# A change to a kernel

A Trainium2 kernel in Tile. Each change is traced through the code before it is run; then its result is given, and at the end why.

## The inputs

From the reference program:

~~~python
D_MODEL = 2048
BATCH = 1
SEQ = 256
DEPTH = 2
DEC_BATCH = 8
DEC_SEQ = 8
PAST_LEN = 1024
PAGE_SIZE = 128
H_A = 4
DK_A = 128
DV_A = 256
W_A = H_A * DV_A
RET_CHUNK = 128
ROPE_BASE = 10000.0
N_POOL_GROUPS = 4
W_B = 1024
GW_B = W_B // N_POOL_GROUPS
POOL_WINDOWS = (2, 4, 8, 16)
POOL_BUF = 15
H_C = 16
KV_C = 4
G_C = H_C // KV_C
HD_C = 64
W_C = H_C * HD_C
WINDOW = 128
ATT_BLOCK = 128
NUM_BUCKETS = 32
MAX_DISTANCE = 128
SPLITS = (H_A * DK_A, H_A * DK_A, W_A, W_A,
          W_B, W_B,
          H_C * HD_C, KV_C * HD_C, KV_C * HD_C, W_C,
          D_MODEL, D_MODEL, D_MODEL)
N_IN = 13824
LN_EPS = 1e-5
RMS_EPS = 1e-6
kernel_name = 'hybrid_retention_pool_swa_deepnorm_step'
_drawn_inputs = setup_inputs
def setup_inputs(seed: int = 0) -> dict:
    key = jax.random.key(seed)
    ks = jax.random.split(key, 20)
    beta = (8.0 * DEPTH) ** -0.25
    nrm = lambda k, shape: jax.random.normal(k, shape, dtype=jnp.float32)
    win = min(WINDOW, PAST_LEN)
    return {
        'x_prompt': nrm(ks[0], (BATCH, SEQ, D_MODEL)),
        'x_sample': nrm(ks[1], (DEC_BATCH, DEC_SEQ, D_MODEL)),
        'state_ret': nrm(ks[2], (DEPTH, DEC_BATCH, H_A, DK_A, DV_A)),
        'cache_win_k': nrm(ks[3], (DEPTH, DEC_BATCH, win, KV_C, HD_C)),
        'cache_win_v': nrm(ks[4], (DEPTH, DEC_BATCH, win, KV_C, HD_C)),
        'state_pool': nrm(ks[5], (DEPTH, DEC_BATCH, POOL_BUF, W_B)),
        'w_in': nrm(ks[6], (DEPTH, D_MODEL, N_IN)) * D_MODEL ** -0.5,
        'w_ret_o': nrm(ks[7], (DEPTH, W_A, D_MODEL)) * (W_A ** -0.5 * beta),
        'w_pool_map': nrm(ks[8], (DEPTH, N_POOL_GROUPS, GW_B, GW_B)) * GW_B ** -0.5,
        'pool_scale': 1.0 + 0.1 * nrm(ks[9], (DEPTH, W_B)),
        'w_pool_o': nrm(ks[10], (DEPTH, W_B, D_MODEL)) * (W_B ** -0.5 * beta),
        'attn_sinks': 0.5 * nrm(ks[11], (DEPTH, H_C)),
        'w_att_o': nrm(ks[12], (DEPTH, W_C, D_MODEL)) * (W_C ** -0.5 * beta),
        'w_out': nrm(ks[13], (DEPTH, D_MODEL, D_MODEL)) * (D_MODEL ** -0.5 * beta),
        'ln_g': 1.0 + 0.02 * nrm(ks[14], (DEPTH, D_MODEL)),
        'ln_b': 0.02 * nrm(ks[15], (DEPTH, D_MODEL)),
        'rel_bias': 0.5 * nrm(ks[16], (NUM_BUCKETS, H_C)),
    }
def setup_inputs(seed=0):
    import zlib
    import numpy as np
    out = dict(_drawn_inputs(seed))
    spreads = {}
    factors = {'pool_scale': 7.844, 'attn_sinks': 27.709, 'w_att_o': 3.17, 'rel_bias': 8.0}
    for name, (base, spread) in spreads.items():
        noise = np.random.default_rng([zlib.crc32(name.encode()), seed]).standard_normal(out[name].shape)
        drawn = base * np.exp(spread * noise) if base else spread * noise
        out[name] = __import__('jax').numpy.asarray(drawn.astype(out[name].dtype))
    for name, factor in factors.items():
        out[name] = (out[name] * factor).astype(out[name].dtype)
    return out
~~~

## The kernel

This version passes the check below. Parts that the changes do not touch are left out, as marked.

~~~python
import math
from collections import deque
from contextlib import ExitStack
import numpy as np
import concourse.bass as bass
import concourse.tile as tile
from concourse import mybir
from concourse.masks import make_identity
F32 = mybir.dt.float32
F32R = mybir.dt.float32r
AF = mybir.ActivationFunctionType
ALU = mybir.AluOpType
AX = mybir.AxisListType
D = 2048
DEPTH = 2
NP = 256
NB, NT = 8, 8
T = NP + NB * NT
PAST = 1024
HA, DK, DV = 4, 128, 256
# ... lines 21 to 23 left out
HW = POOL_BUF + NT
EXTW = EXT + NB * HW
BUCKET_START = list(range(17)) + [19, 21, 24, 27, 31, 35, 40, 46, 52, 59, 67, 77, 87, 99, 113]
NEG = -3.0e38
ROW = 128 * 384
ALPHA = (2.0 * DEPTH) ** 0.25
LN_EPS, RMS_EPS = 1e-5, 1e-6
SPLITS = (512, 512, 1024, 1024, 1024, 1024, 1024, 256, 256, 1024, 2048, 2048, 2048)
NAMES = ("qa", "ka", "va", "ga", "ub", "gb", "qc", "kc", "vc", "gc", "ma", "mb", "mc")
OFF = dict(zip(NAMES, np.concatenate([[0], np.cumsum(SPLITS)[:-1]]).tolist()))
CH = 8
def att_rows(t):
    p, g = divmod(t, 4)
    lo, hi = (2 * p) * 4 + g, (2 * p + 1) * 4 + g
    return np.concatenate([np.arange(lo * 64, lo * 64 + 64), np.arange(hi * 64, hi * 64 + 64)])
# ... lines 39 to 46 stand in the diff
        if i >= 3 and i % 2:
            g += [[("pm", i - 3)], [("pm", i - 2)]]
    g.append([("qa", 0)])
    g += [[("pm", 6)], [("pm", 7)]]
    for h in range(HA):
# ... lines 52 to 62 stand in the diff
    return g
def layer_blocks():
    out = []
    for grp in layer_groups():
        for k in range(n_k(grp[0][0])):
            out += [(kind, i, k) for kind, i in grp]
    return out
NBLK = len(layer_blocks())
NCHUNK = DEPTH * NBLK // CH
assert NBLK % CH == 0
class Job:
    __slots__ = ("kind", "i", "ps", "left")
    def __init__(self, kind, i):
        self.kind, self.i, self.ps, self.left = kind, i, None, n_k(kind)
class Step:
    def __init__(self, ctx, tc, io):
# ... lines 79 to 95 stand in the diff
        return self.mp.tile(shape, dt, tag="m", name=name)
    def s(self, n, name="s"):
        return self.sp.tile([128, n], F32, tag="s", name=name)
    def p(self, shape, name="p"):
        return self.pp.tile(shape, F32, tag="p", name=name)
    def const(self, name, shape, src=None, eng=None):
        t = self.cp.tile(shape, F32, tag=name, name=name)
# ... lines 103 to 112 stand in the diff
            t = self.raw.pop(c)
            h = self.hp.tile([128, CH, 128], F32R, tag="h", name="h")
            lo = self.lp.tile([128, CH, 128], F32R, tag="l", name="l")
            self.nc.scalar.activation(out=h, in_=t, func=AF.Copy)
            self.nc.vector.tensor_tensor(out=lo, in0=t, in1=h[:].bitcast(F32), op=ALU.subtract)
            self.H[c], self.L[c] = h, lo
    def copy(self, out, in_):
        self.nc.scalar.activation(out=out, in_=in_, func=AF.Copy)
    def tt(self, out, a, b, op, eng=None):
        (eng or self.nc.vector).tensor_tensor(out=out, in0=a, in1=b, op=op)
    def stt(self, out, a, s, b, op0, op1):
        self.nc.vector.scalar_tensor_tensor(out=out, in0=a, scalar=s, in1=b, op0=op0, op1=op1)
    def ts(self, out, a, s1, s2=None, op0=ALU.mult, op1=ALU.add):
        if s2 is None:
            self.nc.vector.tensor_scalar(out=out, in0=a, scalar1=s1, scalar2=None, op0=op0)
        else:
            self.nc.vector.tensor_scalar(out=out, in0=a, scalar1=s1, scalar2=s2, op0=op0, op1=op1)
    def mm(self, out, lhsT, rhs, start=True, stop=True):
        self.nc.tensor.matmul(out, lhsT=lhsT, rhs=rhs, start=start, stop=stop)
    def add_mm(self, out, lhsT, rhs):
        self.nc.tensor.matmul(out, lhsT=lhsT, rhs=rhs, start=False, stop=True, skip_group_check=True)
    def tr(self, out, in_):
        n = in_.shape[0]
        self.nc.tensor.transpose(out, in_, self.ident[:n, :n])
    def hl(self, h, lo, src):
        self.copy(h, src)
        self.tt(lo, src, h.bitcast(F32), ALU.subtract)
    def rsqrt(self, src, scale, eps_col, shape):
        v = self.m(shape, name="rs_v")
        y = self.m(shape, name="rs_y")
        t = self.m(shape, name="rs_t")
        self.ts(v, src, scale, eps_col, ALU.mult, ALU.add)
        self.nc.scalar.activation(out=t, in_=v, func=AF.Sqrt)
        self.nc.vector.reciprocal(out=y, in_=t)
        self.nc.scalar.activation(out=t, in_=y, func=AF.Square)
        self.tt(t, t, v, ALU.mult)
        self.ts(t, t, -0.5, 1.5)
        self.tt(y, y, t, ALU.mult)
        return y
    def bg(self, lane, gen):
        self.lanes[lane].append(gen)
    def step(self, lane):
        q = self.lanes[lane]
        while q:
            try:
                next(q[0])
                return True
            except StopIteration:
# ... lines 161 to 167 stand in the diff
            pass
    def setup(self):
        nc, io = self.nc, self.io
        self.ident = self.const("ident", [128, 128])
        make_identity(nc, self.ident[:])
        self.ones = self.const("ones", [128, 128])
        nc.vector.memset(self.ones, 1.0)
# ... lines 175 to 191 stand in the diff
            b = (BUCKET_START + [128])[n + 1] - 1
            nc.vector.tensor_copy(
                out=zt[:, 255 - b:256 - a],
                in_=rb[:, 31 - n:32 - n].to_broadcast([16, b - a + 1]),
            )
# ... lines 197 to 202 stand in the diff
            row = 4 * kv * ROW
            for b4 in range(4):
# ... lines 205 to 210 stand in the diff
        self.kdec = self.const("kdec", [128, HA], io["c_kdec"])
        self.kdecS = self.const("kdecS", [128, HA, NT], io["c_kdecs"])
        self.cnt = self.const("cnt", [128, 4, 16], io["c_cnt"])
# ... lines 214 to 230 stand in the diff
            self.begin_layer()
            for grp in layer_groups():
                jobs = [Job(kind, i) for kind, i in grp]
                self.before(jobs[0].kind, jobs[0].i)
                for k in range(n_k(grp[0][0])):
# ... lines 236 to 249 stand in the diff
                            pos = 0
                            self.H.pop(c)
                            self.L.pop(c)
                            c += 1
                            self.pump()
        for lane in self.lanes:
            self.drain(lane)
# ... lines 257 to 264 stand in the diff
        self.mm(job.ps, h, rh, first, False)
        self.mm(job.ps, h, rl, False, False)
        self.mm(job.ps, lo, rh, False, last)
        job.left -= 1
        if last:
            getattr(self, "done_" + job.kind)(job.i, job.ps)
    def part(self, pair, k):
        return pair[0][k // 4][:, k % 4, :], pair[1][k // 4][:, k % 4, :]
    def pair(self, n, name):
        return (
            [self.g([128, 4, T], F32R, name=f"{name}h{i}") for i in range(n)],
            [self.g([128, 4, T], F32R, name=f"{name}l{i}") for i in range(n)],
        )
    def rhs(self, job, k):
        kind = job.kind
        if kind in ("ya", "yb", "yc"):
            return self.part(self.gated[kind[1]], k)
        if kind == "pm":
# ... lines 283 to 287 left out
    def begin_layer(self):
        l, zs = self.l, getattr(self, "z", None)
        self.gated, self.pt, self.acc, self.sig = {}, {}, None, {}
# ... lines 291 to 293 left out
        self.att = {}
        self.ret = {}
        self.preB = None
        self.oA = None
    def need_x(self, k):
        while self.xk <= k:
            try:
                next(self.x_gen)
            except StopIteration:
                pass
            self.xk += 1
    def x_from_input(self):
        self.x = ([], [])
        for k in range(16):
            if k % 4 == 0:
                self.x[0].append(self.g([128, 4, T], F32R, name=f"xh{k}"))
                self.x[1].append(self.g([128, 4, T], F32R, name=f"xl{k}"))
            h, lo = self.part(self.x, k)
# ... lines 312 to 326 stand in the diff
        if kind == "wo" and i == 0:
            self.z = [self.g([128, 4, T], name=f"z{n}") for n in range(4)]
    def rotary(self, ps, dst, scale):
        sw = self.m([128, T], name="sw")
        t = self.m([128, T], name="rt")
        self.copy(sw[0:64, :], ps[64:128, :])
        self.copy(sw[64:128, :], ps[0:64, :])
        if scale is None:
            self.tt(t, ps, self.rot[:, 0, :], ALU.mult)
            self.tt(sw, sw, self.rot[:, 1, :], ALU.mult)
        else:
            self.stt(t, ps, scale, self.rot[:, 0, :], ALU.mult, ALU.mult)
            self.stt(sw, sw, scale, self.rot[:, 1, :], ALU.mult, ALU.mult)
        self.tt(dst, t, sw, ALU.add)
    def done_qa(self, h, ps):
        nc = self.nc
# ... lines 343 to 351 stand in the diff
        qs = q[:, 256:T].rearrange("p (b t) -> p b t", b=NB)
# ... lines 353 to 363 stand in the diff
        kp = r["a2"][:, 2, :].rearrange("p (b r t) -> p b r t", b=NB, t=NT)
        nc.vector.tensor_copy(out=kp[:, :, 0:3, :], in_=ks.unsqueeze(2).to_broadcast([128, NB, 3, NT]))
        kd = self.m([128, NB, NT], name="kd")
        self.tt(kd, ks, self.kdecS[:, h, :].unsqueeze(1).to_broadcast([128, NB, NT]), ALU.mult)
        kdp = c1[:, 0, :].rearrange("p (b r t) -> p b r t", b=NB, t=NT)
# ... lines 369 to 393 stand in the diff
        smS = a1[:, 1024:1280].rearrange("p (c i) -> p c i", c=2)
        bb = self.g([128, 1280], name="bb")
        vtok = bb[:, 0:512].rearrange("p (c v) -> p c v", c=2)
        ktok = bb[:, 512:768].rearrange("p (c v) -> p c v", c=2)
        oS = bb[:, 768:1280].rearrange("p (c v) -> p c v", c=2)
        yield
        pk = self.p([128, 2, 128])
        pv = self.p([128, 2, 256])
        for c in range(2):
            self.tr(pk[:, c, :], k[:, 128 * c:128 * c + 128])
        for c in range(2):
            for vt in range(2):
                self.tr(pv[:, c, 128 * vt:128 * vt + 128], vf[vt][:, 128 * c:128 * c + 128])
        self.ts(ktok, pk, self.kdec[:, h:h + 1])
        self.copy(vtok, pv)
        yield
        ps = self.p([128, 2, 128])
        for c in range(2):
            self.mm(ps[:, c, :], k[:, 128 * c:128 * c + 128], q[:, 128 * c:128 * c + 128])
        pm = self.p([128, 2, 128])
        for c in range(2):
            self.mm(pm[:, c, :], a2[:, 2, 128 * c:128 * c + 128], a2[:, 0, 128 * c:128 * c + 128])
# ... lines 416 to 432 stand in the diff
        s1, s2 = a2[:, 3, :], a2[:, 4, :]
        pS = self.p([128, 256])
        self.mm(pS, ktok[:, 0, :], vtok[:, 0, :])
        self.copy(s1, pS)
        for c in range(2):
            po = self.p([128, 256])
            self.mm(po, smS[:, c, :], vsT[:, c, :].bitcast(F32))
            for b in range(4):
                lo = (4 * c + b) * 32
                self.add_mm(po[32 * b:32 * b + 32, :], a2[:, 1, lo:lo + 32], s0[b // 2][:, b % 2, c, :])
            self.copy(oS[:, c, :], po)
        yield
# ... lines 445 to 448 left out
        for vt in range(2):
            vc = slice(128 * vt, 128 * vt + 128)
            self.mm(po[:, vt, 0:128], vtok[:, 0, vc], sm[:, 0, :])
            self.mm(po[:, vt, 128:256], vtok[:, 1, vc], sm[:, 1, :], True, False)
            self.mm(po[:, vt, 128:256], s1[:, vc], qd, False, True)
        pS = self.p([128, 256])
        self.mm(pS, ktok[:, 1, :], vtok[:, 1, :])
        self.copy(oA[:, :, 0:256], po)
# ... lines 457 to 462 stand in the diff
                self.tr(pt[:, vt, c, :], oS[:, c, 128 * vt:128 * vt + 128])
        for vt in range(2):
            self.copy(
                oA[:, vt, 256:T].rearrange("p (b t) -> p b t", t=NT),
# ... lines 467 to 482 stand in the diff
        self.tt(sq[0], sq[0], sq[1], ALU.add)
        yield
        pr = self.p([128, T])
        self.mm(pr, self.ones, sq[0])
        y = self.rsqrt(pr, 1.0 / DV, self.eps[:, 1:2], [128, T])
        for i in range(2):
            self.tt(oA[:, i, :], oA[:, i, :], y, ALU.mult)
        yield
    def gate(self, b, j, ps, src):
        g = self.m([128, T], name="gt")
        self.nc.scalar.activation(out=g, in_=ps, func=AF.Silu)
        self.tt(g, g, src, ALU.mult)
        h, lo = self.part(self.gated[b], j)
        self.hl(h, lo, g)
# ... lines 497 to 551 left out
        self.att[p] = dict(kv=kv, ck=ck, cv=cv)
# ... lines 553 to 575 left out
        nc.vector.reciprocal(out=rec, in_=sm)
        for i in range(n):
            self.ts(s[:, i, :], s[:, i, :], rec[:, i:i + 1])
    def attention(self, l, p, a):
# ... lines 580 to 589 left out
        vt = self.m([128, 512], name="vtok")
# ... lines 591 to 593 left out
        def load_bias(hf):
            b = self.g([128, 4, 256], name="bias")
            row = 4 * (2 * p + hf) * ROW
            src = bass.AP(self.zd.tensor, self.zd.offset + row + 127, [[383, 128], [ROW, 4], [1, 256]])
# ... lines 598 to 605 left out
        yield
        pv = self.p([128, 4, 128])
        for c in range(2):
            self.tr(pv[:, c, :], vT[:, 128 * c:128 * c + 128])
            self.tr(pv[0:32, 2 + c, :], vT[:, NP + 32 * c:NP + 32 * c + 32])
        self.copy(vtok, pv[:, 0:2, :])
        self.copy(vn, pv[0:32, 2:4, :])
        self.oC[p] = oC = self.g([128, 4, T], name="oC")
        yield
        pt0 = self.g([128, 2, 4, 128], name="pt0")
        ps = [self.p([128, 4, 128]) for _ in range(2)]
        for g in range(4):
            for hf, r in enumerate(halves):
                self.mm(ps[hf][:, g, :], q[r, g, 0:128], kT[r, 0:128])
        s = [self.m([128, 4, 128], name="sc") for _ in range(2)]
        for hf in range(2):
# ... lines 622 to 627 stand in the diff
                self.tr(pt[:, g, :], s[hf][:, g, :])
            self.copy(pt0[:, hf], pt)
        yield
        po = self.p([128, 4, 128])
        for hf, r in enumerate(halves):
            self.mm(po[r], vtok[:, 0, r], pt0[:, hf])
        self.copy(oC[:, :, 0:128], po)
        pt1 = [self.g([128, 2, 4, 128], name=f"pt1{c}") for c in range(2)]
        for g in (0, 2):
            ps = [self.p([128, 2, 256]) for _ in range(2)]
            for i in range(2):
                for hf, r in enumerate(halves):
                    self.mm(ps[hf][:, i, :], q[r, g + i, 128:256], kT[r, 0:256])
            s = [self.m([128, 2, 256], name="sc") for _ in range(2)]
            for hf in range(2):
# ... lines 643 to 648 stand in the diff
                    for i in range(2):
                        self.tr(pt[:, c, i, :], s[hf][:, i, 128 * c:128 * c + 128])
                for c in range(2):
                    self.copy(pt1[c][:, hf, g:g + 2, :], pt[:, c])
            yield
        po = self.p([128, 4, 128])
        for hf, r in enumerate(halves):
            for c in range(2):
                self.mm(po[r], vtok[:, c, r], pt1[c][:, hf], c == 0, c == 1)
        self.copy(oC[:, :, 128:256], po)
        for c in range(2):
            ps = [self.p([128, 256]) for _ in range(2)]
            for hf, r in enumerate(halves):
                self.mm(ps[hf][:, 160:256], qsf[r, c, :], kT[r, 192 + 32 * c:288 + 32 * c])
            for b in range(4):
                o = slice(32 * b, 32 * b + 32)
                for hf, r in enumerate(halves):
                    self.mm(ps[hf][o, 0:128], qsf[r, c, o], ck[r, 4 * c + b, :])
            s = self.m([128, 2, 160], name="sc")
            for hf in range(2):
                bs = self.biasS[:, 2 * p + hf, :]
                self.stt(s[:, hf, 0:128], ps[hf][:, 0:128], 0.125, bs[:, 0:128], ALU.mult, ALU.add)
                self.stt(s[:, hf, 128:160], ps[hf][:, 224:256], 0.125, bs[:, 128:160], ALU.mult, ALU.add)
# ... lines 672 to 677 stand in the diff
                self.tr(pt[0:32, 2 + hf, :], s[:, hf, 128:160])
            sT = self.m([128, 4, 128], name="sT")
            self.copy(sT[:, 0:2, :], pt[:, 0:2, :])
            self.copy(sT[0:32, 2:4, :], pt[0:32, 2:4, :])
            yield
            po = self.p([128, 4, 4, NT])
            for hf, r in enumerate(halves):
                self.mm(po[r], vn[:, c, r], sT[0:32, 2 + hf, :])
                for b in range(4):
                    self.add_mm(po[r, b], cv[:, 4 * c + b, r], sT[:, hf, 32 * b:32 * b + 32])
            cols = oC[:, :, NP + 32 * c:NP + 32 * c + 32].rearrange("p g (b t) -> p b g t", t=NT)
            self.copy(cols, po)
        yield
    def done_gc(self, j, ps):
        self.gate("c", j, ps, self.oC[j // 4][:, j % 4, :])
    def done_ma(self, j, ps):
        t = self.m([128, T], name="sig")
# ... lines 695 to 704 stand in the diff
    def done_yc(self, j, ps):
        t = self.m([128, T], name="yc")
        self.tt(t, self.sig.pop(j), ps, ALU.mult)
        self.tt(t, t, self.acc[j // 4][:, j % 4, :], ALU.add)
        h, lo = self.part(self.merged, j)
# ... lines 710 to 761 stand in the diff
            if final:
# ... lines 763 to 773 stand in the diff
            pass
    def copies(self):
        for l in range(DEPTH):
            for o, i in (("o_wkc", "ckr"), ("o_wvc", "cv")):
                self.nc.gpsimd.dma_start(out=self.io[o][l], in_=self.io[i][l, :, NT:, :])
def constants():
    f = np.float32
    half = DK // 2
    inv = (10000.0 ** (-np.arange(half) / half)).astype(f)
    pos = np.concatenate([np.arange(NP), np.tile(PAST + np.arange(NT), NB)]).astype(f)
    ang = (pos[None, :] * inv[:, None]).astype(f)
    cos, sin = np.cos(ang).astype(f), np.sin(ang).astype(f)
    rot = np.stack([np.concatenate([cos, cos]), np.concatenate([-sin, sin])], axis=1)
    lg = np.log1p(-np.exp2(-5.0 - np.arange(HA, dtype=f))).astype(f)
    i = np.arange(128, dtype=f)
    diff = i[None, :] - i[:, None]
    dmask = np.where(diff[:, None, :] >= 0, np.exp(lg[None, :, None] * np.maximum(diff, 0)[:, None, :]), 0)
    qdec = np.broadcast_to(np.exp(lg[:, None] * (i + 1)[None, :]), (128, HA, 128))
    kdec = np.exp(lg[None, :] * (127.0 - i)[:, None])
    kdecs = np.broadcast_to(np.exp(lg[:, None] * (7.0 - np.arange(NT, dtype=f))[None, :]), (128, HA, NT))
    r = np.arange(128)
    jb, jg, jt = r // 32, (r % 32) // 8, r % 8
    ok = (jb[:, None] == jb[None, :]) & (jg[:, None] != 1) & (jg[:, None] < 3) & (jg[None, :] == 0)
# ... lines 797 to 803 stand in the diff
    n = 0
    for l in range(DEPTH):
        for kind, i, k in layer_blocks():
            if kind == "pm":
                g, j = divmod(i, 2)
                blk = a["w_pool_map"][l, g, 128 * k:128 * k + 128, 128 * j:128 * j + 128]
            elif kind in ("ya", "yb"):
                src = a["w_ret_o" if kind == "ya" else "w_pool_o"]
                blk = src[l, 128 * k:128 * k + 128, 128 * i:128 * i + 128]
            elif kind == "yc":
                blk = a["w_att_o"][l][att_rows(k), 128 * i:128 * i + 128]
            elif kind == "wo":
                blk = a["w_out"][l, 128 * k:128 * k + 128, 128 * i:128 * i + 128]
            elif kind in ("qc", "gc"):
                blk = a["w_in"][l, 128 * k:128 * k + 128][:, OFF[kind] + att_rows(i)]
            else:
                o = OFF[kind] + 128 * i
# ... lines 821 to 834 left out
def kernel(**inputs):
# ... lines 836 to 842 left out
    arrays = dict(
        w=weight_blocks(a),
        x=x.T.reshape(16, 128, T).transpose(1, 0, 2),
        s0=a["state_ret"].reshape(DEPTH, 2, 4, HA, DK, DV).transpose(0, 3, 4, 2, 1, 5),
# ... lines 847 to 860 left out
    io = {}
    for k, v in arrays.items():
        io[k] = nc.dram_tensor(k, v.shape, mybir.dt.from_np(v.dtype), kind="ExternalInput").ap()
    for k, shape in OUTPUTS.items():
        io[k] = nc.dram_tensor(k, shape, F32, kind="ExternalOutput").ap()
    with tile.TileContext(nc) as tc:
        with ExitStack() as ctx:
            st = Step(ctx, tc, io)
# ... lines 869 to 881 left out
        outs.append(np.concatenate([r[o], new], axis=2).reshape(DEPTH, NB, 128, 4, 64))
    pool = r["o_pool"].transpose(0, 3, 4, 2, 1).reshape(DEPTH, 9, POOL_BUF, 1024)
    outs += [pool[:, 0:1], pool[:, 1:]]
    return tuple(np.ascontiguousarray(o) for o in outs)
~~~

## The check

Each version is built for the chip and then run in the instruction-level simulator with its race detector on. The run must end, and the outputs must be finite and agree with the reference within bounds. A version can fail by a data race, a semaphore race, a deadlock, NaN or inf, wrong values, a read of memory that it has not written, or a refusal by the build. The simulator fills memory that was never written with NaN and refuses most reads of bytes that still belong to an earlier tile. Tile gives a tile its slot at its first write; tiles of one tag take their slots in the order in which the code first writes them, while other ready work may be reordered; a deadlock over slots is found when the kernel is built. The race detector takes semaphore waits and drains, with what follows from them, as order. Queue order serves between TensorE's matmuls and transposes, except in the row-tile case below; on another engine it does not order a compute instruction's write after an earlier compute instruction's read, whatever the distance. It also counts as data races, when nothing orders them, two engines on one PSUM bank and 32-partition quadrant, reads included; two matmuls from different row tiles of one tiling mode into one bank and quadrant; and two Pool instructions in which different Q7 cores both read or both write the same 16 partitions, the cores being counted from each operand's start partition. A wait on an engine's compute instruction covers its earlier compute instructions. Most reads of SBUF or PSUM bytes last written under another tensor's name are refused, padding included.

## Change 1, to the kernel above

~~~diff
--- before.py
+++ after.py
@@ -39,8 +39,8 @@
 def n_k(kind):
     return {"ya": 8, "yb": 8, "yc": 8, "pm": 2}.get(kind, 16)
 def layer_groups():
-    g = [[("kc", 0), ("vc", 0), ("qc", 0)]]
-    g += [[("qc", t)] for t in (1, 2, 3)]
+    g = [[("kc", 0), ("vc", 0), ("qc", 0), ("qc", 1)]]
+    g += [[("qc", t)] for t in (2, 3)]
     g += [[("kc", 1)], [("vc", 1)]] + [[("qc", t)] for t in (4, 5, 6, 7)]
     for i in range(8):
         g.append([("ub", i)])
@@ -52,11 +52,8 @@
         if h:
             g.append([("qa", h)])
         g += [[("ka", h)], [("va", 2 * h)], [("va", 2 * h + 1)]]
-    g += [[("gb", i)] for i in range(8)]
-    g += [[("ga", i)] for i in range(8)]
-    for b in "abc":
-        if b == "c":
-            g += [[("gc", i)] for i in range(8)]
+    for b in "bac":
+        g += [[("g" + b, i)] for i in range(8)]
         for j in range(0, 16, 2):
             g += [[("m" + b, j)], [("m" + b, j + 1)], [("y" + b, j)], [("y" + b, j + 1)]]
     g += [[("wo", j)] for j in range(16)]
@@ -79,17 +76,17 @@
         self.tc, self.nc, self.io = tc, tc.nc, io
         pool = lambda n, b, **kw: ctx.enter_context(tc.tile_pool(name=n, bufs=b, **kw))
         self.cp = pool("const", 1)
-        self.gp = pool("gran", 26)
+        self.gp = pool("gran", 24)
         self.mp = pool("mid", 11)
         self.sp = pool("small", 8)
-        self.wp = pool("w", 4)
+        self.wp = pool("w", 6)
         self.hp = pool("wh", 3)
         self.lp = pool("wl", 3)
         self.pd = pool("psd", 3, space=bass.MemoryType.PSUM)
         self.pp = pool("psp", 5, space=bass.MemoryType.PSUM)
         self.dp = pool("dram", 1, space=bass.MemoryType.DRAM)
         self.raw, self.H, self.L = {}, {}, {}
-        self.lanes = {"att": deque(), "ret": deque(), "misc": deque()}
+        self.lanes = {"att": deque(), "ret0": deque(), "ret1": deque(), "misc": deque()}
     def g(self, shape, dt=F32, name="g"):
         return self.gp.tile(shape, dt, tag="g", name=name)
     def m(self, shape, dt=F32, name="m"):
@@ -103,10 +100,12 @@
         if src is not None:
             (eng or self.nc.gpsimd).dma_start(out=t, in_=src)
         return t
-    def load(self, c):
+    def load(self, c, parts=1):
         if c < NCHUNK:
             t = self.wp.tile([128, CH, 128], F32, tag="w", name="w")
-            self.nc.sync.dma_start(out=t, in_=self.io["w"][c])
+            n = CH // parts
+            for i in range(0, CH, n):
+                self.nc.sync.dma_start(out=t[:, i:i + n], in_=self.io["w"][c, :, i:i + n])
             self.raw[c] = t
     def split(self, c):
         if c < NCHUNK:
@@ -161,7 +160,7 @@
                 q.popleft()
         return False
     def pump(self):
-        for lane in ("misc", "att", "ret"):
+        for lane in self.lanes:
             self.step(lane)
     def drain(self, lane):
         while self.step(lane):
@@ -175,17 +174,22 @@
         self.eps = self.const("eps", [128, 2])
         nc.vector.memset(self.eps[:, 0:1], LN_EPS)
         nc.vector.memset(self.eps[:, 1:2], RMS_EPS)
+        yield
         self.rot = self.const("rot", [128, 2, T], io["c_rot"])
         self.sinkP = self.const("sinkP", [128, DEPTH, 16], io["sink_p"])
         self.sinkS = self.const("sinkS", [128, DEPTH, 4], io["sink_s"])
         self.nsinkP = self.const("nsinkP", [128, DEPTH, 16])
         self.nsinkS = self.const("nsinkS", [128, DEPTH, 4])
+        yield
+        yield
         self.ts(self.nsinkP, self.sinkP, -1.0)
         self.ts(self.nsinkS, self.sinkS, -1.0)
         zt = self.m([16, 384], name="zt")
         rb = self.m([16, 32], name="rb")
         nc.gpsimd.dma_start(out=rb, in_=io["rel"])
         nc.vector.memset(zt, NEG)
+        yield
+        yield
         self.copy(zt[:, 240:256], rb[:, 16:32])
         for n in range(16, 32):
             a = BUCKET_START[n]
@@ -197,6 +201,7 @@
         zd = self.dp.tile([16, 128, 384], F32, name="zd")
         nc.gpsimd.dma_start(out=zd, in_=zt.unsqueeze(1).to_broadcast([16, 128, 384]))
         self.zd = zd[:]
+        yield
         self.biasS = self.const("biasS", [128, 4, 160])
         nc.vector.memset(self.biasS, NEG)
         for kv in range(4):
@@ -205,6 +210,7 @@
                 for o, n, c0 in ((127, 128, 0), (255, 8, 128 + 8 * b4)):
                     src = bass.AP(self.zd.tensor, self.zd.offset + row + o, [[ROW, 4], [383, 8], [1, n]])
                     nc.gpsimd.dma_start(out=self.biasS[32 * b4:32 * b4 + 32, kv, c0:c0 + n], in_=src)
+            yield
         self.dmask = self.const("dmask", [128, HA, 128], io["c_dmask"])
         self.qdec = self.const("qdec", [128, HA, 128], io["c_qdec"])
         self.maskS = self.const("maskS", [128, HA, 128], io["c_masks"])
@@ -214,17 +220,25 @@
         self.pscale = self.const("pscale", [128, DEPTH, 8], io["pool_scale"])
         self.lng = self.const("lng", [128, DEPTH, 16], io["ln_g"])
         self.lnb = self.const("lnb", [128, DEPTH, 16], io["ln_b"])
+        self.bmask = self.const("bmask", [128, 4, 80], io["c_bmask"])
+        yield
     def run(self):
         nc = self.nc
         self.x_in = [self.g([128, 4, T], name=f"xin{i}") for i in range(4)]
-        for i in range(4):
-            for a in range(0, 4, 2):
-                nc.scalar.dma_start(
-                    out=self.x_in[i][:, a:a + 2, :], in_=self.io["x"][:, 4 * i + a:4 * i + a + 2, :]
-                )
-            if i < 4:
-                self.load(i)
-        self.setup()
+        def load_x(k, n):
+            nc.sync.dma_start(
+                out=self.x_in[k // 4][:, k % 4:k % 4 + n, :], in_=self.io["x"][:, k:k + n, :]
+            )
+        self.load(0, 2)
+        load_x(0, 2)
+        for c in range(1, 4):
+            self.load(c)
+            load_x(2 * c, 2)
+        load_x(8, 4)
+        self.load(4)
+        load_x(12, 4)
+        self.load(5)
+        self.bg("misc", self.setup())
         c = pos = 0
         for layer in range(DEPTH):
             self.l = layer
@@ -236,14 +250,13 @@
                     for job in jobs:
                         if pos == 0:
                             if c == 0:
-                                self.need_x(0)
                                 self.split(0)
+                                self.need_x(1)
                                 self.split(1)
-                            if c:
-                                self.load(c + 3)
                             self.split(c + 2)
-                        if job.kind in ("kc", "vc", "qc") and len(jobs) > 1:
-                            self.need_x(min(k + 1, 15))
+                            self.load(c + 6)
+                        if len(jobs) > 1:
+                            self.need_x(min(k + 2, 15))
                         self.block(job, k, c, pos)
                         pos += 1
                         if pos == CH:
@@ -257,8 +270,10 @@
         self.need_x(15)
     def block(self, job, k, c, pos):
         if job.ps is None:
-            job.ps = self.pd.tile([128, T], F32, tag="d", name="d")
-            job.left = n_k(job.kind)
+            if job.kind == "qc" and job.i == 1:
+                job.ps = self.p([128, T])
+            else:
+                job.ps = self.pd.tile([128, T], F32, tag="d", name="d")
         rh, rl = self.rhs(job, k)
         first, last = k == 0, job.left == 1
         h, lo = self.H[c][:, pos, :], self.L[c][:, pos, :]
@@ -312,15 +327,11 @@
             self.hl(h, lo, self.x_in[k // 4][:, k % 4, :])
             yield
     def before(self, kind, i):
-        if kind == "gb" and i == 0:
-            self.drain("att")
-            self.gated["b"] = self.pair(2, "gb")
-        if kind == "ga" and i == 0:
-            self.drain("ret")
-            self.gated["a"] = self.pair(2, "ga")
-        if kind == "gc" and i == 0:
-            self.gated["c"] = self.pair(2, "gc")
-        if kind == "ya" and i == 0:
+        if kind[0] == "g" and i == 0:
+            for lane in {"gb": (), "ga": ("ret0", "ret1"), "gc": ("att",)}[kind]:
+                self.drain(lane)
+            self.gated[kind[1]] = self.pair(2, kind)
+        if kind == "yb" and i == 0:
             self.acc = [self.g([128, 4, T], name=f"acc{n}") for n in range(4)]
         if kind == "yc" and i == 0:
             self.merged = self.pair(4, "mg")
@@ -343,9 +354,6 @@
         a1 = self.g([128, 1280], name="a1")
         a2 = self.g([128, 5, 256], name="a2")
         nc.gpsimd.memset(a2[:, 0:3, :], 0.0)
-        s0 = [self.g([128, 2, 2, DV], name=f"s0{i}") for i in range(2)]
-        for i in range(2):
-            nc.gpsimd.dma_start(out=s0[i], in_=self.io["s0"][self.l, h, :, 2 * i:2 * i + 2])
         q = a1[:, 0:T]
         self.rotary(ps, q, None)
         self.tt(a1[:, 640:768], q[:, 128:256], self.qdec[:, h, :], ALU.mult)
@@ -353,11 +361,13 @@
         pads = a2.rearrange("p n (b c) -> p n b c", b=NB)
         nc.vector.tensor_copy(out=pads[:, 0, :, 0:NT], in_=qs)
         self.tt(pads[:, 1, :, 0:NT], qs, self.qdec[:, h, 0:NT].unsqueeze(1).to_broadcast([128, NB, NT]), ALU.mult)
-        self.ret[h] = dict(a1=a1, a2=a2, s0=s0)
+        self.ret[h] = dict(a1=a1, a2=a2)
     def done_ka(self, h, ps):
         nc, r = self.nc, self.ret[h]
-        c1 = self.g([128, 3, 256], F32R, name="c1")
-        nc.gpsimd.memset(c1[:].bitcast(F32), 0.0)
+        c1 = self.g([128, 4, 256], F32R, name="c1")
+        vp = self.m([128, 2, 256], F32R, name="vp")
+        nc.gpsimd.memset(c1[:, 0, :].bitcast(F32), 0.0)
+        nc.gpsimd.memset(vp[:].bitcast(F32), 0.0)
         k = r["a1"][:, T:2 * T]
         self.rotary(ps, k, DK ** -0.5)
         ks = k[:, 256:T].rearrange("p (b t) -> p b t", b=NB)
@@ -369,25 +379,28 @@
         self.copy(kdp[:, :, 0, :], kd)
         self.copy(kdp[:, :, 2, :], kd)
         self.tt(kdp[:, :, 1, :], kd, kdp[:, :, 0, :].bitcast(F32), ALU.subtract)
-        r["c1"] = c1
-        r["v"] = []
+        r["c1"], r["vp"], r["v"] = c1, vp, []
     def done_va(self, i, ps):
         h, vt = divmod(i, 2)
         r = self.ret[h]
+        if not vt:
+            r["s0"] = [self.g([128, 2, 2, DV], name=f"s0{n}") for n in range(2)]
+            for n in range(2):
+                self.nc.gpsimd.dma_start(out=r["s0"][n], in_=self.io["s0"][self.l, h, :, 2 * n:2 * n + 2])
         v = self.m([128, T], name="vf")
         self.copy(v, ps)
         r["v"].append(v)
         vs = v[:, 256:T].rearrange("p (b t) -> p b t", b=NB)
-        vp = r["c1"][:, 1 + vt, :].rearrange("p (b r t) -> p b r t", b=NB, t=NT)
+        vp = r["vp"][:, vt, :].rearrange("p (b r t) -> p b r t", b=NB, t=NT)
         self.copy(vp[:, :, 0, :], vs)
         self.copy(vp[:, :, 1, :], vs)
         self.tt(vp[:, :, 2, :], vs, vp[:, :, 0, :].bitcast(F32), ALU.subtract)
         if vt:
-            self.bg("ret", self.retention(self.l, h, r))
+            self.bg(f"ret{h % 2}", self.retention(self.l, h, r))
     def retention(self, l, h, r):
         nc = self.nc
         lg = np.log1p(-np.exp2(np.float32(-5.0 - h)))
-        a1, a2, c1, s0, vf = r["a1"], r["a2"], r["c1"], r["s0"], r["v"]
+        a1, a2, c1, vp, s0, vf = r["a1"], r["a2"], r["c1"], r["vp"], r["s0"], r["v"]
         q, k = a1[:, 0:T], a1[:, T:2 * T]
         qd = a1[:, 640:768]
         sm = a1[:, 768:1024].rearrange("p (c i) -> p c i", c=2)
@@ -416,17 +429,16 @@
         self.tt(sm, ps, self.dmask[:, h, :].unsqueeze(1).to_broadcast([128, 2, 128]), ALU.mult)
         self.tt(smS, pm, self.maskS[:, h, :].unsqueeze(1).to_broadcast([128, 2, 128]), ALU.mult)
         yield
-        c2 = self.g([128, 3, 256], F32R, name="c2")
-        ksT = c2[:, 0, :].rearrange("p (c i) -> p c i", c=2)
-        vsT = c2[:, 1:3, :]
+        ksT = c1[:, 1, :].rearrange("p (c i) -> p c i", c=2)
+        vsT = c1[:, 2:4, :]
         pk = self.p([128, 2, 128])
         pv = self.p([128, 2, 256])
-        c1f = c1[:].bitcast(F32)
+        kdf, vpf = c1[:, 0, :].bitcast(F32), vp[:].bitcast(F32)
         for c in range(2):
-            self.tr(pk[:, c, :], c1f[:, 0, 128 * c:128 * c + 128])
+            self.tr(pk[:, c, :], kdf[:, 128 * c:128 * c + 128])
         for c in range(2):
             for vt in range(2):
-                self.tr(pv[:, c, 128 * vt:128 * vt + 128], c1f[:, 1 + vt, 128 * c:128 * c + 128])
+                self.tr(pv[:, c, 128 * vt:128 * vt + 128], vpf[:, vt, 128 * c:128 * c + 128])
         self.copy(ksT, pk)
         self.copy(vsT, pv)
         yield
@@ -457,6 +469,16 @@
         self.stt(s2, s1, float(np.exp(lg * 128)), pS, ALU.mult, ALU.add)
         nc.gpsimd.dma_start(out=self.io["o_retp"][l, h], in_=s2)
         yield
+        for b in range(4):
+            rr = slice(32 * b, 32 * b + 32)
+            pu = self.p([128, 2, 256])
+            for c in range(2):
+                self.mm(pu[:, c, :], ksT[rr, c, :], vsT[rr, c, :])
+            sb = s0[b // 2][:, b % 2]
+            self.stt(sb, sb, float(np.exp(lg * 8)), pu, ALU.mult, ALU.add)
+            if b % 2:
+                nc.gpsimd.dma_start(out=self.io["o_rets"][l, h, :, b - 1:b + 1], in_=s0[b // 2])
+                yield
         pt = self.p([128, 2, 2, 128])
         for c in range(2):
             for vt in range(2):
@@ -467,16 +489,6 @@
                 pt[:, vt].rearrange("p c (b u) -> p (c b) u", u=32)[:, :, 0:NT],
             )
         yield
-        for b in range(4):
-            rr = slice(32 * b, 32 * b + 32)
-            pu = self.p([128, 2, 256])
-            for c in range(2):
-                self.mm(pu[:, c, :], ksT[rr, c, :], vsT[rr, c, :])
-            sb = s0[b // 2][:, b % 2]
-            self.stt(sb, sb, float(np.exp(lg * 8)), pu, ALU.mult, ALU.add)
-            yield
-            if b % 2:
-                nc.gpsimd.dma_start(out=self.io["o_rets"][l, h, :, b - 1:b + 1], in_=s0[b // 2])
         sq = [self.m([128, T], name=f"sq{i}") for i in range(2)]
         for i in range(2):
             nc.scalar.activation(out=sq[i], in_=oA[:, i, :], func=AF.Square)
@@ -622,6 +634,7 @@
             self.stt(s[hf], ps[hf], 0.125, bias[hf][:, :, 128:256], ALU.mult, ALU.add)
             self.softmax(s[hf], 4, *sinks(hf, 0, 4))
             yield
+            yield
         for hf in range(2):
             pt = self.p([128, 4, 128])
             for g in range(4):
@@ -643,6 +656,7 @@
                 self.stt(s[hf], ps[hf], 0.125, bias[hf][:, g:g + 2, :], ALU.mult, ALU.add)
                 self.softmax(s[hf], 2, *sinks(hf, g, 2))
                 yield
+            yield
             for hf in range(2):
                 pt = self.p([128, 2, 2, 128])
                 for c in range(2):
@@ -672,6 +686,7 @@
             ks = slice(2 * p, 2 * p + 2)
             self.softmax(s, 2, self.sinkS[:, l, ks], self.nsinkS[:, l, ks])
             yield
+            yield
             pt = self.p([128, 4, 128])
             for hf in range(2):
                 self.tr(pt[:, hf, :], s[:, hf, 0:128])
@@ -695,10 +710,10 @@
         self.nc.scalar.activation(out=t, in_=ps, func=AF.Sigmoid)
         self.sig[j] = t
     done_mb = done_mc = done_ma
+    def done_yb(self, j, ps):
+        self.tt(self.acc[j // 4][:, j % 4, :], self.sig.pop(j), ps, ALU.mult)
     def done_ya(self, j, ps):
-        self.tt(self.acc[j // 4][:, j % 4, :], self.sig.pop(j), ps, ALU.mult)
-    def done_yb(self, j, ps):
-        t = self.m([128, T], name="yb")
+        t = self.m([128, T], name="ya")
         self.tt(t, self.sig.pop(j), ps, ALU.mult)
         a = self.acc[j // 4][:, j % 4, :]
         self.tt(a, a, t, ALU.add, self.nc.gpsimd)
@@ -710,52 +725,103 @@
         self.hl(h, lo, t[:])
     def done_wo(self, j, ps):
         z = self.z[j // 4][:, j % 4, :]
-        h, lo = self.part(self.x, j)
-        self.stt(z, h.bitcast(F32), ALPHA, ps, ALU.mult, ALU.add)
-        self.stt(z, lo.bitcast(F32), ALPHA, z, ALU.mult, ALU.add)
+        if j < 2:
+            h, lo = self.part(self.x, j)
+            self.stt(z, h.bitcast(F32), ALPHA, ps, ALU.mult, ALU.add)
+            self.stt(z, lo.bitcast(F32), ALPHA, z, ALU.mult, ALU.add)
+        else:
+            self.tt(z, z, ps, ALU.add)
         if j == 0:
             self.bg("misc", self.center(z))
-        else:
-            if j == 1:
-                self.drain("misc")
-                self.moments(0)
-            self.moments(j)
+            return
+        if j == 1:
+            self.drain("misc")
+            for i in range(2):
+                zi = self.z[0][:, i, :]
+                self.tt(zi, zi, self.cen, ALU.subtract)
+            self.S = self.m([128, T], name="S")
+            self.Q = self.m([128, T], name="Q")
+            self.nc.vector.tensor_copy(out=self.S, in_=self.z[0][:, 0, :])
+            self.nc.scalar.activation(out=self.Q, in_=self.z[0][:, 0, :], func=AF.Square)
+        if j < 15:
+            sq = self.m([128, T], name="sqz")
+            self.nc.scalar.activation(out=sq, in_=z, func=AF.Square)
+            self.tt(self.S, self.S, z, ALU.add)
+            self.tt(self.Q, self.Q, sq, ALU.add)
+            n = self.z[(j + 1) // 4][:, (j + 1) % 4, :]
+            h, lo = self.part(self.x, j + 1)
+            self.stt(n, lo.bitcast(F32), ALPHA, self.cen, ALU.mult, ALU.subtract)
+            self.stt(n, h.bitcast(F32), ALPHA, n, ALU.mult, ALU.add)
+        if j == 14:
+            self.pS, self.pQ = self.p([128, 80]), self.p([128, 80])
+            self.sums(self.pS, self.S, True)
+            self.sums(self.pQ, self.Q, True)
+            dummy = self.s(1)
+            self.nc.scalar.activation(out=dummy, in_=self.eps[:, 0:1], func=AF.Sqrt)
+        if j == 15:
+            sq = self.m([128, T], name="sqz")
+            self.nc.scalar.activation(out=sq, in_=z, func=AF.Square)
+            self.sums(self.pS, z, False)
+            self.sums(self.pQ, sq, False)
     def center(self, z):
+        yield
         pc = self.p([128, T])
         self.mm(pc, self.ones, z)
         self.cen = self.m([128, T], name="cen")
         self.ts(self.cen, pc, 1.0 / 128)
         yield
-    def moments(self, j):
-        z = self.z[j // 4][:, j % 4, :]
-        self.tt(z, z, self.cen, ALU.subtract)
-        if j == 0:
-            self.S = self.m([128, T], name="S")
-            self.Q = self.m([128, T], name="Q")
-            self.nc.scalar.activation(out=self.Q, in_=z, func=AF.Square)
-            self.nc.vector.tensor_copy(out=self.S, in_=z)
-            return
-        sq = self.m([128, T], name="sqz")
-        self.nc.scalar.activation(out=sq, in_=z, func=AF.Square)
-        self.tt(self.S, self.S, z, ALU.add)
-        self.tt(self.Q, self.Q, sq, ALU.add)
+    def sums(self, out, src, first):
+        for g in range(4):
+            o = out[32 * g:32 * g + 32, :]
+            a = src[:, 80 * g:80 * g + 80]
+            if first:
+                self.mm(o, self.ones[:, 0:32], a)
+            else:
+                self.add_mm(o, self.ones[:, 0:32], a)
+    def spread(self, src):
+        t = self.m([128, 4, 80], name="sprd")
+        self.tt(t, src.unsqueeze(1).to_broadcast([128, 4, 80]), self.bmask, ALU.mult)
+        ps = self.p([128, T])
+        self.mm(ps, self.ones, t.rearrange("p g i -> p (g i)"))
+        return ps
     def norm(self, l, zs, final):
         nc = self.nc
-        pS, pQ = self.p([128, T]), self.p([128, T])
-        self.mm(pS, self.ones, self.S)
-        self.mm(pQ, self.ones, self.Q)
-        mu = self.m([128, T], name="mu")
-        var = self.m([128, T], name="var")
-        self.ts(mu, pS, 1.0 / D)
-        nc.scalar.activation(out=var, in_=mu, func=AF.Square)
-        self.stt(var, pQ, 1.0 / D, var, ALU.mult, ALU.subtract)
-        y = self.rsqrt(var, 1.0, self.eps[:, 0:1], [128, T])
+        st = self.m([128, 6, 80], name="st")
+        mu, ms, v, y, t, mr = (st[:, i, :] for i in range(6))
+        self.ts(mu, self.pS, 1.0 / D)
+        self.stt(ms, self.pS, 1.0 / D, mu, ALU.mult, ALU.mult)
+        self.ts(ms, ms, LN_EPS, op0=ALU.subtract)
+        self.stt(v, self.pQ, 1.0 / D, ms, ALU.mult, ALU.subtract)
+        nc.scalar.activation(out=t, in_=v, func=AF.Sqrt)
+        nc.vector.reciprocal(out=y, in_=t)
+        self.stt(t, y, -0.5, y, ALU.mult, ALU.mult)
+        self.tt(t, t, v, ALU.mult)
+        self.stt(y, t, 1.5, y, ALU.add, ALU.mult)
+        pR = self.spread(y)
+        self.tt(mr, mu, y, ALU.mult)
+        pM = self.spread(mr)
+        R = self.m([128, T], name="R")
+        M = self.m([128, T], name="M")
+        self.copy(R, pR)
+        self.copy(M, pM)
         if not final:
             self.x = ([], [])
-        for k in range(16):
+            for k in range(4):
+                self.x[0].append(self.g([128, 4, T], F32R, name=f"xh{k}"))
+                self.x[1].append(self.g([128, 4, T], F32R, name=f"xl{k}"))
+        def scaled(k):
             z = zs[k // 4][:, k % 4, :]
-            self.tt(z, z, mu, ALU.subtract)
-            self.tt(z, z, y, ALU.mult)
+            own = final and k % 3 == 2
+            if own:
+                self.tt(z, z, R, ALU.mult, nc.gpsimd)
+            else:
+                self.tt(z, z, pR, ALU.mult)
+            if own or (k % 2 and not final):
+                self.tt(z, z, M, ALU.subtract, nc.gpsimd)
+            else:
+                self.tt(z, z, pM, ALU.subtract)
+        def affine(k):
+            z = zs[k // 4][:, k % 4, :]
             nc.scalar.activation(
                 out=z, in_=z, func=AF.Identity, bias=self.lnb[:, l, k:k + 1], scale=self.lng[:, l, k:k + 1]
             )
@@ -763,11 +829,18 @@
                 if k % 2:
                     nc.sync.dma_start(out=self.io["o_x"][:, k - 1:k + 1, :], in_=zs[k // 4][:, k % 4 - 1:k % 4 + 1, :])
             else:
-                if k % 4 == 0:
-                    self.x[0].append(self.g([128, 4, T], F32R, name=f"xh{k}"))
-                    self.x[1].append(self.g([128, 4, T], F32R, name=f"xl{k}"))
+                self.copy(self.part(self.x, k)[0], z)
+        scaled(0)
+        scaled(1)
+        affine(0)
+        for k in range(16):
+            if k < 14:
+                scaled(k + 2)
+            if k < 15:
+                affine(k + 1)
+            if not final:
                 h, lo = self.part(self.x, k)
-                self.hl(h, lo, z)
+                self.tt(lo, zs[k // 4][:, k % 4, :], h.bitcast(F32), ALU.subtract)
             yield
     def finish(self):
         for _ in self.norm(DEPTH - 1, self.z, True):
@@ -797,7 +870,10 @@
     dt = (jt[None, :] - jt[:, None]).astype(f)
     masks = np.where((ok & (dt >= 0))[:, None, :], np.exp(lg[None, :, None] * np.maximum(dt, 0)[:, None, :]), 0)
     cnt = np.broadcast_to((1.0 / (1.0 + np.arange(16)))[None, None, :], (128, 4, 16))
-    c = dict(c_rot=rot, c_dmask=dmask, c_qdec=qdec, c_kdec=kdec, c_kdecs=kdecs, c_masks=masks, c_cnt=cnt)
+    bmask = np.zeros((128, 4, 80))
+    for g in range(4):
+        bmask[32 * g, g] = 1
+    c = dict(c_bmask=bmask, c_rot=rot, c_dmask=dmask, c_qdec=qdec, c_kdec=kdec, c_kdecs=kdecs, c_masks=masks, c_cnt=cnt)
     return {k: np.ascontiguousarray(v, dtype=f) for k, v in c.items()}
 def weight_blocks(a):
     w = np.empty((NCHUNK, 128, CH, 128), np.float32)
~~~

### Trace

1. Diff, in order.
- `layer_groups`: `("qc", 1)` joins the first group; gates and branches go b, a, c.
- Pools: `gran` 26 to 24, `w` 4 to 6; lanes `ret0` and `ret1`.
- `load` takes `parts`; `pump` walks `self.lanes`.
- `setup` becomes a generator on `misc`, with a new `bmask`.
- `run`: x and weights both on sync; `load(c + 6)`.
- `block`: qc 1 accumulates in a `psp` bank.
- `before`: drains per gate; `acc` at yb.
- Retention: `c2` folded into `c1` [128,4,256]; padded v in `vp`, tag m; `s0` loaded later; the `pu` loop moved earlier.
- Attention: extra yields.
- `done_wo`, `sums`, `spread`, `norm`: LayerNorm sums in [128,80] PSUM tiles.

2. Space. `g` slots are 1280 fp32 = 5120 B: two fewer give back 10240. `w` slots are 8·128·4 = 4096 B: two more cost 8192. `bmask` is 4·80·4 = 1280. The net is −768 B per partition. New m tiles are at most 2048 B (`vp`), `st` is 1920, and `vtok` [128,512] already needs 2048. Space does not grow.

3. Weights. `load(0, 2)` has n = 4 and fills `t[:, 0:4]` and `t[:, 4:8]`; otherwise n = 8. Before chunk 0, raws 0 to 5 are loaded. Splits 0, 1, 2 are traced, then `load(6)` takes the slot of raw 0, whose readers precede it. Mid-run at c, live raws are c+3 to c+5, plus c+6. `wh` holds c, c+1, c+2 in three slots. `load_x` covers 0-1, 2-3, 4-5, 6-7, 8-11 and 12-15: all 16. `need_x(min(k + 2, 15))` precedes the block that reads k. Dropping `job.left = n_k(...)` is harmless, since `Job.__init__` sets it.

4. Does any constant get read before `setup` traces its write? The first group has 64 blocks, 8 chunks. Pump 1 makes ident, ones and eps; pump 2 rot and sinks; pump 4 nsinks and zt; pump 6 zd; pumps 7 to 10 biasS; pump 11 the rest and `bmask`. Query tiles 2 and 3 end at block 96, so pump 12 is the first that can step attention for pair 0, which needs all four query tiles. `pump` now steps att ahead of misc, but pump 11 is already past. `done_kc(0)` and `done_vc(0)` come after seven pumps; their bodies are left out. Rotary starts near block 348. No printed line reads early.

5. PSUM slots. The first group takes three `psd` slots and one `psp`; setup uses none. At the layer boundary `pS` and `pQ` live on from j = 14; `norm` adds `pR` and `pM`, four of five. `pS` and `pQ` are last read in computing `mu`, `ms` and `v`, and qc 1 needs one slot. Five suffice.

6. `before`. `done_gb` needs no lane that was drained for it except through slots; ga drains both ret lanes before oA is read, and gc drains att before `oC`. yb assigns `acc`, ya adds, yc reads: consistent with the group order. `weight_blocks` walks the same `layer_blocks()`; the total per layer is 2384 blocks = 298 chunks of 8.

7. Retention memory. Is part of `c1` read unwritten? Region 0 is memset and then filled by `kdp`. Regions 1 and 2:4 are fully written by `self.copy(ksT, pk)` and `self.copy(vsT, pv)` (256 and 512 columns) before use. `vp` is wholly memset, then filled, then transposed through `vpf`. `s0` is requested at va with vt = 0, ahead of the lane entry at vt = 1. Closed.

8. The moved `pu` loop uses row tiles 32b with K = 32. The Trainium skill's PSUM page says two row tiles writing one bank and quadrant at once collide. Each b has its own `pu` bank, and its two matmuls share a row tile. Reusing a bank waits for the `stt` that evacuates it. The `s0` update follows, in traced order, the `add_mm` that reads it, and Tile orders that write after the read. The DMA of `s0[b // 2]` comes after both updates at b = 1 and 3.

9. LayerNorm sums. At j = 0, z0 = αx + ps; `center` gives one value per column. At j = 1 both z0 and z1 lose `cen`; S and Q start from z0, then add z1, and z2 is preset to α·lo − cen + α·h. At j = 14, S holds 0 to 14, z15 is preset, and `sums` opens four column tiles of 32 partitions over columns 80g. At j = 15 `add_mm` adds z15. The PSUM page says bits are per bank and quadrant, so each quadrant's start clears only its own; other work has other banks between. All 128 partitions are written.

10. `norm`. `ms` = mean² − eps, so `v` = variance + eps. y is refined as y(1.5 − 0.5·y²·v): right. `bmask[32g, g]` keeps row 32g, whose sums cover columns 80g to 80g+79; the ones matmul spreads it to every partition. Each VectorE instruction takes one PSUM tensor. GpSimd gets `R`, `M` and z, all SBUF. PSUM reads of `pM` by ScalarE (`copy(M, pM)`) and VectorE touch one bank; Tile serialises same-bank pairs of two engines within a tensor. `affine(k + 1)` writes h before iteration k+1 subtracts it; `scaled(k + 2)` reaches 15 at k = 13.

11. Do 24 `gran` slots suffice? In yc: x 8, gated c 4, acc 4, merged 8 = 24, with `oC` already consumed by gc. wo: x 8, merged 8, z 4 = 20. In yb: x 8, gated b 4, acc 4, plus oC and oA, near 20. The tight place is pair 1 of attention beside heads 0 and 1. Pair 0 takes about 22 pumps from 12, so pair 1 ends near 55. Head 0 enters its lane at pump 50 and head 1's `s0` comes at 56. The count there, with the attention tiles still held, is around the limit, and the allocation lines for some of those are left out. After `pt1`, attention takes no further g tile, so what it has traced ahead of a later g tile can run while that tile waits, and that can release slots.

12. Tag m, 11 slots. Attention holds vtok, qS and two scores; a head holds vp and two vf; rotary or rsqrt takes two to four. That stays near 11 at most, with rsqrt of head 0 (pump 61) falling after attention ends. In wo, cen, S, Q and a square make four. No cycle is shown.

13. Weighing. Values, initialisation, bank use and operand legality close on printed lines. The riskiest access is the 24-slot `gran` tag where attention and two heads overlap; what likely closes it is that attention's tail needs no new g tile, while removing `c2` and delaying `s0` lowers the demand. A slot deadlock at build is the remaining possibility. The forecast is a pass.

Verdict before the run: it passes the check (chance of passing: 72 in 100).

### Result

The version passed the check.

## Why change 1 passed

A near version deadlocked:

~~~text
DeadlockException: Deadlock detected!
Tile w_3553 (needed by I-3554, InstDMACopy from kernel.py::108) is waiting for a slot of tag 'w' (without tag= or offset=, a tile's tag is its name) of pool 'w' (bufs=6); all of that tag's slots are held by w_3274, w_3313, w_3359, w_3407, w_3466, w_3504.
Tile s01_3437 (needed by I-3439, InstDMACopy from kernel.py::358) is waiting for a slot of tag 'g' of pool 'gran' (bufs=24); all of that tag's slots are held by a1_3076, a2_2657, a2_3077, a2_3434, c1_3164, c2_3344, oA0_2880, oC_1779, oC_682, preB0_1261, preB1_1262, s00_2659, s00_3079, s00_3436, s01_2660, s01_3080, xh0_113, xh12_331, xh4_177, xh8_255, xl0_114, xl12_332, xl4_178, xl8_256.
[cut]
~~~

From that version to this one (the hunks that bear on the fault; one other is left out):

~~~diff
--- before.py
+++ after.py
@@ -87,5 +87,5 @@
         self.dp = pool("dram", 1, space=bass.MemoryType.DRAM)
         self.raw, self.H, self.L = {}, {}, {}
-        self.lanes = {"att": deque(), "ret": deque(), "misc": deque()}
+        self.lanes = {"att": deque(), "ret0": deque(), "ret1": deque(), "misc": deque()}
     def g(self, shape, dt=F32, name="g"):
         return self.gp.tile(shape, dt, tag="g", name=name)
@@ -161,5 +161,5 @@
         return False
     def pump(self):
-        for lane in ("misc", "att", "ret"):
+        for lane in self.lanes:
             self.step(lane)
     def drain(self, lane):
@@ -354,7 +355,4 @@
         a2 = self.g([128, 5, 256], name="a2")
         nc.gpsimd.memset(a2[:, 0:3, :], 0.0)
-        s0 = [self.g([128, 2, 2, DV], name=f"s0{i}") for i in range(2)]
-        for i in range(2):
-            nc.gpsimd.dma_start(out=s0[i], in_=self.io["s0"][self.l, h, :, 2 * i:2 * i + 2])
         q = a1[:, 0:T]
         self.rotary(ps, q, None)
@@ -364,9 +362,11 @@
         nc.vector.tensor_copy(out=pads[:, 0, :, 0:NT], in_=qs)
         self.tt(pads[:, 1, :, 0:NT], qs, self.qdec[:, h, 0:NT].unsqueeze(1).to_broadcast([128, NB, NT]), ALU.mult)
-        self.ret[h] = dict(a1=a1, a2=a2, s0=s0)
+        self.ret[h] = dict(a1=a1, a2=a2)
     def done_ka(self, h, ps):
         nc, r = self.nc, self.ret[h]
-        c1 = self.g([128, 3, 256], F32R, name="c1")
-        nc.gpsimd.memset(c1[:].bitcast(F32), 0.0)
+        c1 = self.g([128, 4, 256], F32R, name="c1")
+        vp = self.m([128, 2, 256], F32R, name="vp")
+        nc.gpsimd.memset(c1[:, 0, :].bitcast(F32), 0.0)
+        nc.gpsimd.memset(vp[:].bitcast(F32), 0.0)
         k = r["a1"][:, T:2 * T]
         self.rotary(ps, k, DK ** -0.5)
@@ -380,23 +380,26 @@
         self.copy(kdp[:, :, 2, :], kd)
         self.tt(kdp[:, :, 1, :], kd, kdp[:, :, 0, :].bitcast(F32), ALU.subtract)
-        r["c1"] = c1
-        r["v"] = []
+        r["c1"], r["vp"], r["v"] = c1, vp, []
     def done_va(self, i, ps):
         h, vt = divmod(i, 2)
         r = self.ret[h]
+        if not vt:
+            r["s0"] = [self.g([128, 2, 2, DV], name=f"s0{n}") for n in range(2)]
+            for n in range(2):
+                self.nc.gpsimd.dma_start(out=r["s0"][n], in_=self.io["s0"][self.l, h, :, 2 * n:2 * n + 2])
         v = self.m([128, T], name="vf")
         self.copy(v, ps)
         r["v"].append(v)
         vs = v[:, 256:T].rearrange("p (b t) -> p b t", b=NB)
-        vp = r["c1"][:, 1 + vt, :].rearrange("p (b r t) -> p b r t", b=NB, t=NT)
+        vp = r["vp"][:, vt, :].rearrange("p (b r t) -> p b r t", b=NB, t=NT)
         self.copy(vp[:, :, 0, :], vs)
         self.copy(vp[:, :, 1, :], vs)
         self.tt(vp[:, :, 2, :], vs, vp[:, :, 0, :].bitcast(F32), ALU.subtract)
         if vt:
-            self.bg("ret", self.retention(self.l, h, r))
+            self.bg(f"ret{h % 2}", self.retention(self.l, h, r))
     def retention(self, l, h, r):
         nc = self.nc
         lg = np.log1p(-np.exp2(np.float32(-5.0 - h)))
-        a1, a2, c1, s0, vf = r["a1"], r["a2"], r["c1"], r["s0"], r["v"]
+        a1, a2, c1, vp, s0, vf = r["a1"], r["a2"], r["c1"], r["vp"], r["s0"], r["v"]
         q, k = a1[:, 0:T], a1[:, T:2 * T]
         qd = a1[:, 640:768]
@@ -427,15 +430,14 @@
         self.tt(smS, pm, self.maskS[:, h, :].unsqueeze(1).to_broadcast([128, 2, 128]), ALU.mult)
         yield
-        c2 = self.g([128, 3, 256], F32R, name="c2")
-        ksT = c2[:, 0, :].rearrange("p (c i) -> p c i", c=2)
-        vsT = c2[:, 1:3, :]
+        ksT = c1[:, 1, :].rearrange("p (c i) -> p c i", c=2)
+        vsT = c1[:, 2:4, :]
         pk = self.p([128, 2, 128])
         pv = self.p([128, 2, 256])
-        c1f = c1[:].bitcast(F32)
+        kdf, vpf = c1[:, 0, :].bitcast(F32), vp[:].bitcast(F32)
         for c in range(2):
-            self.tr(pk[:, c, :], c1f[:, 0, 128 * c:128 * c + 128])
+            self.tr(pk[:, c, :], kdf[:, 128 * c:128 * c + 128])
         for c in range(2):
             for vt in range(2):
-                self.tr(pv[:, c, 128 * vt:128 * vt + 128], c1f[:, 1 + vt, 128 * c:128 * c + 128])
+                self.tr(pv[:, c, 128 * vt:128 * vt + 128], vpf[:, vt, 128 * c:128 * c + 128])
         self.copy(ksT, pk)
         self.copy(vsT, pv)
@@ -468,4 +470,14 @@
         nc.gpsimd.dma_start(out=self.io["o_retp"][l, h], in_=s2)
         yield
+        for b in range(4):
+            rr = slice(32 * b, 32 * b + 32)
+            pu = self.p([128, 2, 256])
+            for c in range(2):
+                self.mm(pu[:, c, :], ksT[rr, c, :], vsT[rr, c, :])
+            sb = s0[b // 2][:, b % 2]
+            self.stt(sb, sb, float(np.exp(lg * 8)), pu, ALU.mult, ALU.add)
+            if b % 2:
+                nc.gpsimd.dma_start(out=self.io["o_rets"][l, h, :, b - 1:b + 1], in_=s0[b // 2])
+                yield
         pt = self.p([128, 2, 2, 128])
         for c in range(2):
@@ -478,14 +490,4 @@
             )
         yield
-        for b in range(4):
-            rr = slice(32 * b, 32 * b + 32)
-            pu = self.p([128, 2, 256])
-            for c in range(2):
-                self.mm(pu[:, c, :], ksT[rr, c, :], vsT[rr, c, :])
-            sb = s0[b // 2][:, b % 2]
-            self.stt(sb, sb, float(np.exp(lg * 8)), pu, ALU.mult, ALU.add)
-            yield
-            if b % 2:
-                nc.gpsimd.dma_start(out=self.io["o_rets"][l, h, :, b - 1:b + 1], in_=s0[b // 2])
         sq = [self.m([128, T], name=f"sq{i}") for i in range(2)]
         for i in range(2):
~~~

The tightest place is the `gran` tag with 24 slots while consecutive retention heads overlap. The message's deadlock list holds 8 x tiles, 2 `oC`, 2 `preB`, `oA0` and 11 head tiles: three `a2`, three `s00`, two `s01`, one each of `a1`, `c1`, `c2`. That is all 24, and `s01_3437` waits, of the third head in the list, which the printed counts make head 3.

A head brings 64 blocks, so 8 pumps. In the near version one `ret` lane needed 13 printed yields per head and updated `s0` in yields 8 to 11. Head 0 enters at pump 50 and fills the lane to pump 62, so head 1, which enters at 58, first steps at 63. Head 3's `done_qa` runs before pump 68, after five steps of head 1, so `s0` and `c2` of head 1 were still needed when head 3 asked for its own `s0`. The numbers in the names agree: `c2_3344` comes after `c1_3164` of the next head, whereas head 0's `c2`, at pump 53, would come before head 1's `c1`.

In this version `self.bg(f"ret{h % 2}", ...)` gives each lane 16 pumps for 11 printed yields. The `pu` loop ends at yield 8, pump 57 for head 0 and 65 for head 1. `done_va` takes `s0` only when `not vt`, and `ksT = c1[:, 1, :]` drops `c2`. The rule, slots handed out in first-write order with a deadlock found at build, comes from the task's account of Tile and from the message. The rest of the cycle is cut; which of these lines alone suffices is not run.

On a chip. No chip run of this version is shown, and a pass in the simulator leaves that open.

The trace in hindsight. Step 11 decided it, and reached the right tag by an incomplete reason. Not borne out there: "The tight place is pair 1 of attention beside heads 0 and 1". The near run jammed at head 3's `s0`, with both `oC` present and no other attention tile held; its list also has `preB0`, `preB1` and `oA0`, which the step does not name at its tight place. Step 13 credits removing `c2` and delaying `s0`, but neither step credits the two lanes or the earlier `pu` loop. Step 12: "rsqrt of head 0 (pump 61)" is the 11th step from pump 50, so pump 60 by the printed yields. Step 11's attention count rested in part on left-out lines. The pass settles the slot doubts of steps 11 and 12.

To carry over. When pool slots are cut and generators are pumped on a fixed beat, count the steps a generator needs against the pumps between arrivals, and list the tiles each overlapping instance still holds when the next one asks for its own.
